# A change to a kernel

A Trainium2 kernel in raw Bass. Each change is traced through the code before it is run; then its result is given, and at the end why.

## The inputs

From the reference program:

~~~python
D_MODEL = 1024
BATCH = 1
SEQ = 256
DEPTH = 1
DILATED_PATTERNS = ((128, 1), (512, 4), (2048, 16))
N_GROUPS = len(DILATED_PATTERNS)
HEADS_PER_GROUP = 4
N_HEADS_A = N_GROUPS * HEADS_PER_GROUP
HEAD_DIM = 128
QKV_WIDTH = N_HEADS_A * HEAD_DIM
ATTN_OUT = HEADS_PER_GROUP * HEAD_DIM
CONV_DIM = D_MODEL
CONV_WIDTH = 31
D_FF = 2816
FFN_CONV_WIDTH = 3
N_BUCKETS = 32
MAX_DISTANCE = 2048
IN_WIDTH = 3 * QKV_WIDTH + 2 * CONV_DIM + 2 * D_MODEL
RMS_EPS = 1e-6
LN_EPS = 1e-5
NEG_INF = -1e30
CHUNK = 64
Q_BLOCK = 128
D_A = D_MODEL // 2
N_A = 64
H_A = D_A // N_A
LORA_W = max(32, int(round(1.8 * D_A ** 0.5 / 32)) * 32)
LORA_A = max(32, int(round(1.8 * D_A ** 0.5 / 32)) * 32)
LORA_G = max(32, int(round(0.6 * D_A ** 0.8 / 32)) * 32)
LNX_EPS = 64e-5
D_B = D_MODEL // 2
HD_B = 64
H_B = D_B // HD_B
D_FF_2 = ((8 * D_MODEL // 3 + 255) // 256) * 256
SHIFT_COLS = 3 * D_A + LORA_W + LORA_A + LORA_G
FOX_COLS = 3 * D_B + H_B
_drawn_inputs = setup_inputs
def setup_inputs(seed=0):
    out = dict(first_inputs(seed))
    for name, value in second_inputs(seed + 1).items():
        if name != "x":
            out[name + "_2"] = value
    return out
def setup_inputs(seed=0):
    import zlib
    import numpy as np
    out = dict(_drawn_inputs(seed))
    spreads = {}
    factors = {'b_gate': 7.942,
     'conv_ln_b': 3.286,
     'ffn_conv_b': 3.199,
     'ffn1_norm_2': 4.361,
     'mix_norm_2': 3.067,
     'rwkv_w_up_2': 8.0,
     'rwkv_a0_2': 8.0,
     'rwkv_k_k_2': 53.776,
     'rwkv_k_a_2': 6.026,
     'rwkv_lnx_g_2': 33.593,
     'rwkv_lnx_b_2': 64.0,
     'fox_f_bias_2': 2.793,
     'fox_q_norm_2': 8.0,
     'fox_k_norm_2': 8.0,
     'ffn2_norm_2': 4.808}
    for name, (base, spread) in spreads.items():
        noise = np.random.default_rng([zlib.crc32(name.encode()), seed]).standard_normal(out[name].shape)
        drawn = base * np.exp(spread * noise) if base else spread * noise
        out[name] = __import__('jax').numpy.asarray(drawn.astype(out[name].dtype))
    for name, factor in factors.items():
        out[name] = (out[name] * factor).astype(out[name].dtype)
    return out
~~~

## The kernel

This version passes the check below. Parts that the changes do not touch are left out, as marked.

~~~python
import math
from contextlib import ExitStack
import numpy as np
import concourse.bass as bass
from concourse import mybir
F32 = mybir.dt.float32
F32R = mybir.dt.float32r
ALU = mybir.AluOpType
ACT = mybir.ActivationFunctionType
AX = mybir.AxisListType
P = 128
T = 256
TT = T // P
D = 1024
NT = D // P
HEAD = 128
GROUPS = 3
HPG = 4
QKV = GROUPS * HPG * HEAD
# ... lines 20 to 64 left out
    def one(self, name):
        self.count[name] = self.count.get(name, 0) + 1
        return 1
def block_pair(nc, inp, out, scratch, shifted):
    ctx = ExitStack()
    with ctx:
        S = Signals(nc, ctx)
        def sb(name, shape, dt=F32):
            return ctx.enter_context(nc.sbuf_tensor(name, shape, dt))
        bank = [ctx.enter_context(nc.psum_tensor(f"bank{b}", [P, 512], F32)) for b in range(8)]
# ... lines 75 to 78 left out
        Y_hi, Y_lo = sb("Y_hi", [P, NT, T], F32R), sb("Y_lo", [P, NT, T], F32R)
# ... lines 80 to 245 left out
        q_t, k_t = region(0, GROUPS * HPG, T), region(3072, GROUPS * HPG, T)
        v_t = region(6144, TT, QKV)
        c_pad = region(9216, NT, PAD + T)
        s_t = region(9216, 2, 768)
        pT = region(9216 + 1536, 768)
        conv = region(11520, NT, T)
        gate_a = region(13568, NT, T)
        bias_t = region(15616, GROUPS * HPG, T)
# ... lines 254 to 257 left out
        table = region(13568 + 256, GROUPS, 384)
# ... lines 259 to 268 left out
        gained = region(6144, TT, D)
        ar = region(0, NCH * HT, 2 * CHUNK)
        bonus, g_out = region(2048, HT, T), region(3072, HT, T)
        b_dec, k_dec = region(4096, HT, T), region(5120, HT, T)
        r_s, k_s, v_s = region(6144, HT, T), region(7168, HT, T), region(8192, HT, T)
        kk, rate = region(9216, HT, T), region(10240, HT, T)
        dec_prev, dec_inv, dec = region(11264, HT, T), region(12288, HT, T), region(13312, HT, T)
        unshifted = region(14336, 4, T + 1)
        lora_in = region(15364, 2, T + 1)
        lora_act = region(15878, 2, T)
        lora_w = region(16390, 2, HALF)
        early = region(17414, HT, T)
        rate_scaled = b_dec
        forget = region(18440, T)
        x_inv, xt_inv = region(4096, NCH * HT, CHUNK), region(5120, NCH * HT, CHUNK)
        m_b, m_k = region(6144, NCH * HT, 2 * CHUNK), region(9216, NCH * HT, 2 * CHUNK)
        b_tok, k_tok, v_tok = (region(11264 + 1024 * j, NCH * HT, CHUNK) for j in range(3))
        half_1, half_n = region(14336, 2, 8 * CHUNK), region(15360, 2, 8 * CHUNK)
        y_t = region(14336, HT, T)
        state_t, w_s, sa_s = (region(15360 + 256 * j, HT, CHUNK) for j in range(3))
        fq, fk = region(16384, HT, T), region(17408, HT, T)
        fv = region(8192, TT, HALF)
        late_sq = region(5120, HT, T)
        gate_2a, gate_2b = region(6144, NT, T), region(9216, NT, T)
        fs_t, fpT = region(11264, 2, 512), region(12288, 512)
        forget_rows, forget_first = region(0, NH, T), region(12800, NH, P)
        mask_2 = sb("mask_2", [P, 2 * CHUNK])
        levels = sb("levels", [P, 6, CHUNK])
        eye = sb("eye", [P, CHUNK])
        resets = sb("resets", [P, T])
        causal = sb("causal", [P, T])
        small = sb("small", [P, 68])
        head_pick, head_spread = sb("head_pick", [P, 38]), sb("head_spread", [P, HT, P])
        head_rows = diag[0:64, 0, :]
        bank_of, reads, times = {}, {}, [0] * 3
        for n in [*range(A_PA), *range(B0, B_RP)]:
            bank_of[n] = n % 3
            times[n % 3] += 1
            reads[n] = times[n % 3]
        def turned_place(f, ends):
            early, late = (2, 3), (4, 5)
            if ends == B0:
                early, late = (1, 3), (4, 6)
            if ends == 0:
                return bank[1 + f % 7][:, f // 7 * T:f // 7 * T + T]
            if ends == ffn_at[2]:
                early, late = (4, 5), (6, 7)
            c = f % 4 // 2 * T
            return bank[(early, late)[f // 4][f % 2]][:, c:c + T]
        def all_read(before):
            return [max([0] + [reads[n] for n in reads if n < before and bank_of[n] == b]) for b in range(3)]
        EXP_HALF = math.exp(-0.5)
        LEVELS = 5
        FUNITS = HT * TT
        nmax = small[:, 0:4].rearrange("p (b h) -> p b h", b=2)
        den = small[:, 64:68].rearrange("p (b h) -> p b h", b=2)
        rden = small[:, 4:6]
        forget_col = small[:, 8:24].rearrange("p (t h) -> p t h", t=TT)
        dec_end = small[:, 24:40].rearrange("p (t c) -> p t c", t=HT)
        kept, q_gain = small[:, 56:60], small[:, 60:61]
        def second_constants(told, pool, g):
            g.memset(mask_2[:], 1.0).then_inc(S["pool_step"], told.one("pool_step"))
            g.memset(levels[:], 0.0).then_inc(S["pool_step"], told.one("pool_step"))
            g.memset(resets[:], 1.0).then_inc(S["pool_step"], told.one("pool_step"))
            g.memset(causal[:], 0.0).then_inc(S["pool_step"], told.one("pool_step"))
            pool.wait_ge(S["pool_step"], told.value("pool_step"))
            g.memset(resets[:, 0:T:CHUNK], 0.0).then_inc(S["pool_step"], told.one("pool_step"))
            g.affine_select(out=causal[:], in_=causal[:], compare_op=ALU.is_ge, fill=NEG, base=P,
                            pattern=[[-1, T]], channel_multiplier=1).then_inc(S["pool_step"], told.one("pool_step"))
            pool.wait_ge(S["pool_step"], told.value("pool_step"))
            g.memset(head_pick[:], 0.0).then_inc(S["pool_step"], told.one("pool_step"))
            g.memset(head_spread[:], 0.0).then_inc(S["pool_step"], told.one("pool_step"))
            pool.wait_ge(S["pool_step"], told.value("pool_step"))
            g.tensor_copy(head_pick[:, 6:8], head_ones[:, 0:P:HD]).then_inc(S["pool_step"], told.one("pool_step"))
            spread = head_spread[:, :, :].rearrange("p a (h d) -> p a h d", h=2)
            for q in range(2):
                g.affine_select(out=spread, in_=spread, compare_op=ALU.not_equal, fill=1.0, base=-32 * q,
                                pattern=[[-2, HT], [-1, 2], [0, HD]], channel_multiplier=1).then_inc(
                    S["pool_step"], told.one("pool_step"))
                pool.wait_ge(S["pool_step"], told.value("pool_step"))
            for h in range(2):
                a, b = HD * h, HD * (h + 1)
                g.tensor_copy(eye[a:b, :], ident[a:b, a:b]).then_inc(S["pool_step"], told.one("pool_step"))
                pool.wait_ge(S["pool_step"], told.value("pool_step"))
                for k in range(2):
                    v = mask_2[a:b, k * CHUNK:(k + 1) * CHUNK]
                    g.affine_select(out=v, in_=v, compare_op=ALU.is_ge, fill=0.0, base=k - 1,
                                    pattern=[[1, CHUNK]], channel_multiplier=-1).then_inc(
                        S["pool_step"], told.one("pool_step"))
                    pool.wait_ge(S["pool_step"], told.value("pool_step"))
            for n in range(LEVELS + 1):
                w = 2 ** n
                both = levels[:, n, :].rearrange("p (b t) -> p b t", t=2 * w)
                g.memset(both[:, :, w:2 * w], 1.0).then_inc(S["pool_step"], told.one("pool_step"))
                pool.wait_ge(S["pool_step"], told.value("pool_step"))
                for h in range(2):
                    v = both[HD * h:HD * (h + 1)]
                    blocks = CHUNK // (2 * w)
# ... lines 367 to 381 left out
        def pe_mixer(told, pe, state, by_columns, by_tokens, by_rows, rows_to_tokens, turn_late_half, spread):
# ... lines 383 to 519 left out
            for n in range(1, LEVELS + 1):
# ... lines 521 to 531 left out
                elif n < LEVELS:
# ... lines 533 to 595 left out
            def f_scores(it):
                t, i = divmod(it, TT)
# ... lines 598 to 609 left out
            def rwkv_rows(r, k, o0, o1):
# ... lines 611 to 614 left out
                by_rows(B_RP + r, (B_RP + r) % RING, 0, Y_hi, Y_lo, 2 * r, r == 0, r == 1,
                        part=[(k, o) for o in tiles[o0:o1]], ends=k == 1 and o1 == NT)
            f_scores(0)
            for it in range(FUNITS):
                t, i = divmod(it, TT)
# ... lines 620 to 639 left out
                elif it == 6:
# ... lines 641 to 646 left out
                for h in range(2):
                    for kb in range(i + 1):
                        b = h * (i + 1) + kb
                        c = (2 * t + h) * HD
                        mm = pe.matmul(head(bank[7], h, slice(0, P)), fv[:, kb, c:c + HD],
                                       fpT[:, b * P:(b + 1) * P], start=kb == 0, stop=kb == i)
                mm.then_inc(S["f_pv_done"], told.one("f_pv_done"))
            rwkv_rows(1, 1, 3, NT)
            for n in range(B_FP, ffn_at[2]):
                if n < B_WO:
                    r = n - B_FP
                    pe.wait_ge(S["f_out_lo"], FUNITS)
                    by_rows(n, n % RING, 4, Y_hi, Y_lo, HT + 2 * r, r == 0, r == 1, final=r == 1)
# ... lines 660 to 663 left out
        def act_mixer(told, act, a, split, spread, state):
            def copies(ready, count, dst, b, name):
                act.wait_ge(S[ready], count)
                for f in range(2):
                    done = name
                    a.activation(flat(dst[:, 8 * f:8 * f + 8, :]), bank[b + f][:, :], ACT.Copy).then_inc(
# ... lines 670 to 695 left out
            for f in range(2):
                a.activation(flat(g_out[:, 2 * f:2 * f + 2, :]), bank[6 + f][:, :], ACT.Copy).then_inc(
# ... lines 698 to 722 left out
            def v_tokens(j):
                m = B_FOX + 4 + j
                act.wait_ge(S["chunk_used"], m + 1)
                v = [a.activation(fv[:, t, 256 * j:256 * j + 256], bank[bank_of[m]][:, t * T:t * T + T],
                                  ACT.Copy, scale=rcol[:, t:t + 1]) for t in range(TT)]
                v[1].then_inc(S[f"bank{bank_of[m]}_read"], 1)
            for n in range(1, LEVELS + 1):
                if n == 4:
                    v_tokens(0)
                for f in range(2):
                    act.wait_ge(S["p1"], 2 * (n - 1) + f + 1)
                    a.activation(half_1[:, f, :], bank[4][:, :], ACT.Copy).then_inc(
# ... lines 735 to 738 left out
            for c in range(NCH):
                act.wait_ge(S["w_summed"], c + 1)
                a.activation(flat(w_s), bank[4][:, 0:T], ACT.Copy).then_inc(S["w_copied"], told.one("w_copied"))
                act.wait_ge(S["sa_summed"], c + 1)
                a.activation(flat(sa_s), bank[5][:, 0:T], ACT.Copy).then_inc(S["sa_copied"], told.one("sa_copied"))
                act.wait_ge(S["y_summed"], c + 1)
                a.activation(y_t[:, :, c * CHUNK:(c + 1) * CHUNK],
                             bank[7][:, 0:T].rearrange("p (t s) -> p t s", t=HT), ACT.Copy).then_inc(
# ... lines 747 to 769 left out
            for it in range(FUNITS):
                t, i = divmod(it, TT)
                w = 2 * P * (i + 1)
                act.wait_ge(S["f_probs_turned"], it + 1)
                a.activation(fpT[:, 0:w], bank[6][:, 0:w], ACT.Copy).then_inc(S["fpT_ready"], told.one("fpT_ready"))
                act.wait_ge(S["f_pv_done"], it + 1)
                a.activation(Y_hi[:, HT + t, i * P:(i + 1) * P], bank[7][:, 0:P], ACT.Copy).then_inc(
# ... lines 777 to 783 left out
                if it == 3:
                    act.wait_ge(S["y_ready"], 1)
                    a.activation(Y_hi[:, 0:HT, :], y_t, ACT.Copy).then_inc(S["y_hi"], told.one("y_hi"))
            for n in range(B_FP, ffn_at[2]):
# ... lines 788 to 796 left out
                for p in ((0, 1) if n == B_WO - 1 else (2, 3) if n == B_WO else ()):
                    act.wait_ge(S["mixed"], 4 + p + 1)
                    a.activation(X_hi[:, 2 * p:2 * p + 2, :], gate_2a[:, 2 * p:2 * p + 2, :], ACT.Copy).then_inc(
# ... lines 800 to 802 left out
        def dve_mixer(told, dve, v, split, diagonals, out_bank, state):
# ... lines 804 to 812 left out
            def shifted_columns(n):
# ... lines 814 to 816 left out
                v.tensor_tensor(dst, u[:, :, 0:T], u[:, :, 1:T + 1], ALU.subtract).then_inc(
# ... lines 818 to 826 left out
            v.tensor_tensor(early[:, 0:2, :], lora_in[:, :, 0:T], lora_in[:, :, 1:T + 1], ALU.subtract).then_inc(
# ... lines 828 to 872 left out
            v.tensor_tensor(nabs, nabs, z, ALU.subtract).then_inc(S["dve_step"], told.one("dve_step"))
# ... lines 874 to 999 left out
            def f_scores_in(it):
                t, i = divmod(it, TT)
# ... lines 1002 to 1007 left out
                for h in range(2):
                    v.scalar_tensor_tensor(out=fs_t[:, it % 2, h * w:h * w + w],
                                           in0=bank[4 + h][:, 0:w],
                                           scalar=forget_col[:, i, 2 * t + h:2 * t + h + 1],
                                           in1=(forget_first, forget_rows)[i][:, 2 * t + h, :], op0=ALU.subtract, op1=ALU.add).then_inc(
# ... lines 1013 to 1031 left out
            for it in range(FUNITS):
                t, i = divmod(it, TT)
# ... lines 1034 to 1042 left out
                v.tensor_tensor(Y_lo[:, HT + t, i * P:(i + 1) * P], bank[7][:, 0:P],
                                Y_hi[:, HT + t, i * P:(i + 1) * P].bitcast(F32), ALU.subtract).then_inc(
# ... lines 1045 to 1062 left out
                if it == 3:
                    dve.wait_ge(S["y_hi"], 1)
                    v.tensor_tensor(Y_lo[:, 0:HT, :], y_t, Y_hi[:, 0:HT, :].bitcast(F32), ALU.subtract).then_inc(
                        S["y_lo"], told.one("y_lo"))
            for n in range(B_FP, ffn_at[2]):
# ... lines 1068 to 1089 left out
                def mixed_low(p):
                    dve.wait_ge(S["mixed_hi"], 4 + p + 1)
                    v.tensor_tensor(X_lo[:, 2 * p:2 * p + 2, :], gate_2a[:, 2 * p:2 * p + 2, :],
                                    X_hi[:, 2 * p:2 * p + 2, :].bitcast(F32), ALU.subtract).then_inc(
# ... lines 1094 to 1106 left out
        def _(sp):
            told = Count()
            def load(n, slot, parts):
                if RING <= n < 2 * RING:
                    sp.wait_ge(S["w_lo_first"], (4, 6, 7)[n - RING])
                elif RING < n < BY_POOL + RING:
                    sp.wait_ge(S["w_lo_pool"], n - RING - 2)
                elif n >= RING:
# ... lines 1115 to 1139 left out
            sp.dma_start(heads[0:BUCKETS, 0:GROUPS * HPG], inp["rel_bias"]).then_inc(S["rest_landed"], 16)
# ... lines 1141 to 1155 left out
        UNITS = HPG * TT
        SCALE = HEAD ** -0.5
# ... lines 1158 to 1162 left out
        def _(pool):
# ... lines 1164 to 1184 left out
            g.memset(table[0:HPG], NEG).then_inc(S["pool_step"], told.one("pool_step"))
# ... lines 1186 to 1198 left out
            def split(n):
                pool.wait_ge(S["w_hi"], n + 1)
                g.tensor_tensor(w_lo[n % RING][:, :], raw[n % RING][:, :], w_hi[n % RING][:, :].bitcast(F32),
                                ALU.subtract).then_inc(S["w_lo_pool"], told.one("w_lo_pool"))
            src = bass.AP(scratch.tensor, scratch.offset + P - 1, [[384, GROUPS * HPG], [-1, P], [1, T]])
            for n in range(3, BY_POOL):
                split(n)
                if n == 7:
                    pool.wait_ge(S["table_ready"], GROUPS)
                    pool.dma_start(scratch.rearrange("g h d -> h g d"), table[0:HPG]).then_inc(S["bias_moved"], 16)
# ... lines 1209 to 1230 left out
            pool.wait_ge(S["scores_read"], GROUPS * UNITS)
# ... lines 1232 to 1235 left out
            def low_of(n):
                pool.wait_ge(S["w_hi"], n + 1)
                pool.wait_ge(S["w_lo"], n - BY_POOL)
                g.tensor_tensor(w_lo[n % RING][:, :], raw[n % RING][:, :], w_hi[n % RING][:, :].bitcast(F32),
                                ALU.subtract).then_inc(S["w_lo"], told.one("w_lo"))
            low_of(LOW_BY_POOL[0])
            pool.wait_ge(S["decay_summed"], HT)
            g.tensor_tensor(flat(dec_prev), flat(dec_inv), flat(dec), ALU.subtract).then_inc(
# ... lines 1244 to 1267 left out
        def _(act):
# ... lines 1269 to 1271 left out
            def split(n):
# ... lines 1273 to 1278 left out
                a.activation(w_hi[slot][:, :], raw[slot][:, :], ACT.Copy).then_inc(S["w_hi"], told.one("w_hi"))
# ... lines 1280 to 1305 left out
            def spread():
                state["spread"] += 1
                act.wait_ge(S["spread"], state["spread"])
                a.activation(rstd[:], bank[3][:, 0:T], ACT.Copy).then_inc(S["rstd"], told.one("rstd"))
                act.wait_ge(S["rstd"], told.value("rstd"))
            def high_part(f, gain, ends):
# ... lines 1312 to 1314 left out
                a.activation(X_hi[:, f, :], turned_place(f, ends), ACT.Copy, scale=gain_col(gain, f)).then_inc(
# ... lines 1316 to 1339 left out
            for q in range(4):
# ... lines 1341 to 1343 left out
                a.activation(w_hi[0][:, c], raw[0][:, c], ACT.Copy).then_inc(S[name], told.one(name))
                high_part(2 * q + 1, first_gain, 0)
            state["upd"] += 1
            for h in range(2):
# ... lines 1348 to 1350 left out
                a.activation(w_hi[1][:, c], raw[1][:, c], ACT.Copy).then_inc(S[name], told.one(name))
# ... lines 1352 to 1355 left out
            def feed(k):
# ... lines 1357 to 1376 left out
                def f_part(i):
# ... lines 1378 to 1380 left out
                    a.activation(flat(Y_hi[:, 2 * (i % 2):2 * (i % 2) + 2, :]), f_t, ACT.Copy).then_inc(
# ... lines 1382 to 1391 left out
                    split(b0 + 3 * i + 3)
                    f_part(i)
                    split(b0 + 3 * i + 4)
                    gate_part(i + 1)
                    split(b0 + 3 * i + 5)
                val_part(FPAIRS - 1)
                split(b0 + 33)
                f_part(FPAIRS - 1)
                split(b0 + 34)
            for n in range(A_GA):
                if n > 1:
                    split(n + 2)
                if n < A_QKV and n % 2 == 1:
                    act.wait_ge(S[f"bank{bank_of[n]}_read"], reads[n])
                    gate = glu[:, 1, n // 2 % 2, :]
                    a.activation(gate, gate, ACT.Sigmoid).then_inc(S["glu_sigmoid"], told.one("glu_sigmoid"))
                    act.wait_ge(S["glu_sigmoid"], told.value("glu_sigmoid"))
                if n >= A_QKV + 12:
                    j = n - A_QKV - 12
                    act.wait_ge(S["chunk_used"], n + 1)
                    v = [a.activation(v_t[:, t, 256 * j:256 * j + 256], bank[n % 3][:, 256 * t:256 * t + 256],
                                      ACT.Copy, scale=rcol[:, t:t + 1]) for t in range(TT)]
                    v[1].then_inc(S[f"bank{n % 3}_read"], 1)
            def exps(it):
                w = GROUPS * P * (it % TT + 1)
                act.wait_ge(S["row_max"], it + 1)
                a.activation(s_t[:, it % 2, 0:w], s_t[:, it % 2, 0:w], ACT.Exp,
                             bias=small[:, it % 2:it % 2 + 1],
                             accum_out=small[:, 2 + it % 2:3 + it % 2]).then_inc(
                    S["exp_done"], told.one("exp_done"))
            def silu_rows(r):
                if r == PW_ROWS[0]:
                    act.wait_ge(S["normed"], 1)
                for t in (2 * r, 2 * r + 1):
                    a.activation(conv[:, t, :], conv[:, t, :], ACT.Silu, bias=col("conv_ln_b", t),
                                 scale=col("conv_ln_g", t)).then_inc(S["silu"], told.one("silu"))
                act.wait_ge(S["silu"], told.value("silu"))
                dst = Y_hi if r >= 2 else X_hi
                if r == PW_ROWS[2]:
                    act.wait_ge(S["chunk_used"], A_PA)
                a.activation(dst[:, 4 + 2 * (r % 2):6 + 2 * (r % 2), :], conv[:, 2 * r:2 * r + 2, :],
                             ACT.Copy).then_inc(S["silu_hi"], told.one("silu_hi"))
            def gate_sigmoids(which):
                g, name = (gate_a, "gate_a") if which == 0 else (gate_c, "gate_c")
                for t in range(which * NT, which * NT + NT):
                    n = A_GA + t // 2
# ... lines 1438 to 1443 stand in the diff
                nb = GROUPS * (it % TT + 1)
# ... lines 1445 to 1455 stand in the diff
                        S["ln_std"], told.one("ln_std"))
                    state["norm"] += 1
                if it == 1:
                    act.wait_ge(S["centred"], 1)
                    for p in range(4):
                        square(p, flat(conv[:, 2 * p:2 * p + 2, :]))
                if it + 1 < UNITS:
                    exps(it + 1)
# ... lines 1464 to 1473 stand in the diff
                    silu_rows(PW_ROWS[0])
            split(A_GA + UNITS + 2)
            for n in range(A_PA, A_END):
                if n == A_PA:
                    for r in PW_ROWS[2:]:
                        silu_rows(r)
                if n < A_WO - 1:
                    split(n + 3)
                if n == A_PA:
                    gate_sigmoids(0)
                if n == A_PA + 1:
                    gate_sigmoids(1)
                if n == A_WO - 1 or n == A_WO:
                    for p in (0, 1) if n < A_WO else (2, 3):
                        act.wait_ge(S["mixed"], p + 1)
                        a.activation(X_hi[:, 2 * p:2 * p + 2, :], mixed_a[:, 2 * p:2 * p + 2, :], ACT.Copy).then_inc(
                            S["mixed_hi"], told.one("mixed_hi"))
                if n == A_END - 2:
                    root_table()
                if A_WO - 1 <= n < A_END - 1:
                    split(n + 3)
            post_norm(A_END)
            x_scaled("norm_ffn_pre", A_END, ffn_at[0] + 2)
            feed(0)
            post_norm(ffn_at[1])
            x_scaled("ffn1_norm_2", ffn_at[1], ffn_at[1] + 2)
            feed(1)
            root_table()
            x_scaled("mix_norm_2", B0, B0 + 2)
            act_mixer(told, act, a, split, spread, state)
            root_table()
            x_scaled("ffn2_norm_2", ffn_at[2], ffn_at[2] + 2)
            feed(2)
            root_table()
            for t in range(TT):
                root_mean(t, [(x[:, t, 512 * h:512 * (h + 1)], "x_updated", 16 + 2 * t + h + 1) for h in range(2)],
                          stat[:, 6 + t:7 + t], "post_root")
            for t in range(TT):
                act.wait_ge(S["token_rstd"], t + 1)
                act.wait_ge(S["y_gained"], 8 + 2 * t + 2)
                o = out_t[:, t, 512:1024]
                a.activation(o, o, ACT.Copy, scale=stat[:, 8 + t:9 + t]).then_inc(S["out_high"], told.one("out_high"))
        @block.vector
        def _(dve):
            told = Count()
            v = nc.vector
            state = {"column": 0, "rstd": 0, "spread": 0, "xg": 0, "ffn": 0, "squared": 0}
            def split(n):
# ... lines 1522 to 1527 left out
                v.tensor_tensor(w_lo[slot][:, :], raw[slot][:, :], w_hi[slot][:, :].bitcast(F32),
                                ALU.subtract).then_inc(S["w_lo"], told.one("w_lo"))
# ... lines 1530 to 1542 left out
            def low_part(f, gain, ends):
                dve.wait_ge(S["xg_hi"], state["xg"] * NT + f + 1)
                v.scalar_tensor_tensor(out=X_lo[:, f, :], in0=turned_place(f, ends), scalar=gain_col(gain, f),
                                       in1=X_hi[:, f, :].bitcast(F32), op0=ALU.mult, op1=ALU.subtract).then_inc(
# ... lines 1547 to 1614 left out
            def feed(k):
# ... lines 1616 to 1650 left out
                def low_part(i):
# ... lines 1652 to 1654 left out
                    v.tensor_tensor(flat(Y_lo[:, y, :]), f_t, flat(Y_hi[:, y, :]).bitcast(F32),
                                    ALU.subtract).then_inc(S["f_lo"], told.one("f_lo"))
# ... lines 1657 to 1682 left out
            def first_low(n, c, name, count):
                dve.wait_ge(S[name], count)
                v.tensor_tensor(w_lo[n][:, c], raw[n][:, c], w_hi[n][:, c].bitcast(F32), ALU.subtract).then_inc(
# ... lines 1686 to 1695 left out
            def parameters():
# ... lines 1697 to 1700 left out
                v.tensor_copy(table[0:HPG, 0, T - 1 - SPAN:T], bank[6][0:HPG, T - 1 - SPAN:T]).then_inc(
                    S["table_ready"], told.one("table_ready"))
                r = DILATION[1]
                v.tensor_copy(table[0:HPG, 1, r - 1:T:r], bank[6][0:HPG, T + r - 1:2 * T:r]).then_inc(
                    S["table_ready"], told.one("table_ready"))
                r = DILATION[2]
                v.tensor_copy(table[0:HPG, 2, r - 1:T:r], bank[5][0:HPG, r - 1:T:r]).then_inc(
# ... lines 1708 to 1722 left out
            for n in range(A_GA):
                split(n + 2)
                if n < A_QKV:
                    p = n // 2
                    dst = glu[:, n % 2, p % 2, :]
                    out_bank(n, dst.rearrange("p (m t) -> p m t", m=2))
                    if n % 2:
                        dve.wait_ge(S["glu_sigmoid"], p + 1)
                        v.tensor_tensor(c_pad[:, 2 * p:2 * p + 2, PAD:PAD + T],
                                        glu[:, 0, p % 2, :].rearrange("p (m t) -> p m t", m=2),
                                        glu[:, 1, p % 2, :].rearrange("p (m t) -> p m t", m=2), ALU.mult).then_inc(
                            S["dve_step"], told.one("dve_step"))
                        dve.wait_ge(S["dve_step"], told.value("dve_step"))
                elif n < A_QKV + 12:
                    j = n - A_QKV
                    dst = q_t if j < 6 else k_t
                    out_bank(n, dst[:, 2 * (j % 6):2 * (j % 6) + 2, :])
                if n == 2:
                    parameters()
                if n >= 2:
                    convolve(9 if n < A_QKV else 11 if n < A_QKV + 12 else 9)
            def scores_in(it):
                j, i = divmod(it, TT)
                w = P * (i + 1)
                dve.wait_ge(S["scores"], it + 1)
                if it == 0:
                    dve.wait_ge(S["bias_moved"], 48)
                if it - 1 > 0:
                    dve.wait_ge(S["probs_turned"], it - 1)
                for gr in range(GROUPS):
                    src = bank[4 + gr // 2][:, gr % 2 * T:gr % 2 * T + w]
                    v.scalar_tensor_tensor(out=s_t[:, it % 2, gr * w:gr * w + w], in0=src, scalar=SCALE,
                                           in1=bias_t[:, gr * HPG + j, T - w:T], op0=ALU.mult,
                                           op1=ALU.add).then_inc(S["scores_read"], told.one("scores_read"))
                dve.wait_ge(S["scores_read"], GROUPS * (it + 1))
                v.tensor_reduce(small[:, it % 2:it % 2 + 1], s_t[:, it % 2, 0:GROUPS * w], AX.X, ALU.max,
                                negate=True).then_inc(S["row_max"], told.one("row_max"))
            def probs_out(it):
                b, w = it % 2, GROUPS * P * (it % TT + 1)
                dve.wait_ge(S["exp_done"], it + 1)
                v.reciprocal(small[:, 4 + b:5 + b], small[:, 2 + b:3 + b]).then_inc(
                    S["dve_step"], told.one("dve_step"))
                dve.wait_ge(S["dve_step"], told.value("dve_step"))
                v.tensor_scalar(s_t[:, b, 0:w], s_t[:, b, 0:w], small[:, 4 + b:5 + b], None, ALU.mult).then_inc(
                    S["probs"], told.one("probs"))
            def silu_low(k):
                r = PW_ROWS[k]
                hi, lo = (Y_hi, Y_lo) if r >= 2 else (X_hi, X_lo)
                at = slice(4 + 2 * (r % 2), 6 + 2 * (r % 2))
# ... lines 1772 to 1777 stand in the diff
            probs_out(0)
            convolve(len(taps_left))
            split(A_GA + 2)
            for it in range(UNITS):
                n = A_GA + it
                if it == UNITS - 1:
                    silu_low(0)
# ... lines 1785 to 1798 stand in the diff
                    silu_low(1)
                    split(n + 3)
                if it == 0:
                    dve.wait_ge(S["mean_summed"], 1)
                    v.scalar_tensor_tensor(out=conv, in0=over(bank[3][:, 0:T], NT), scalar=-1.0 / D, in1=conv,
                                           op0=ALU.mult, op1=ALU.add).then_inc(S["centred"], told.one("centred"))
# ... lines 1805 to 1810 stand in the diff
                        S["normed"], told.one("normed"))
            for n in range(A_PA, A_END):
                if n < A_WO - 2:
                    split(n + 3)
                if n == A_PA:
                    silu_low(2)
                    silu_low(3)
                if n == A_AO + 1:
                    dve.wait_ge(S["gate_a"], NT)
                    dve.wait_ge(S["chunk_used"], A_PB)
                    for p in range(4):
                        v.tensor_tensor(mixed_a[:, 2 * p:2 * p + 2, :], gate_a[:, 2 * p:2 * p + 2, :],
                                        pairs(4 + p), ALU.mult).then_inc(S["attn_gated"], told.one("attn_gated"))
                    dve.wait_ge(S["gate_c"], NT)
                def gated(p):
                    if p < 3:
                        dve.wait_ge(S["pair_summed"], p + 1)
                    else:
                        dve.wait_ge(S["chunk_used"], A_WO)
                    gc = gate_c[:, 2 * p:2 * p + 2, :]
                    v.tensor_tensor(gc, gc, pairs(p), ALU.mult).then_inc(S["dve_step"], told.one("dve_step"))
                    dve.wait_ge(S["dve_step"], told.value("dve_step"))
                def mixed(p):
                    gc, mp = gate_c[:, 2 * p:2 * p + 2, :], mixed_a[:, 2 * p:2 * p + 2, :]
                    dve.wait_ge(S["attn_gated"], p + 1)
                    v.tensor_tensor(mp, mp, gc, ALU.add).then_inc(S["mixed"], told.one("mixed"))
                def mixed_low(p):
                    dve.wait_ge(S["mixed_hi"], p + 1)
                    v.tensor_tensor(X_lo[:, 2 * p:2 * p + 2, :], mixed_a[:, 2 * p:2 * p + 2, :],
                                    X_hi[:, 2 * p:2 * p + 2, :].bitcast(F32), ALU.subtract).then_inc(
                        S["mixed_lo"], told.one("mixed_lo"))
                if n == A_WO - 1 or n == A_WO:
                    p = 0 if n < A_WO else 2
                    gated(p)
                    mixed(p)
                    gated(p + 1)
                    mixed_low(p)
                    mixed(p + 1)
                    mixed_low(p + 1)
                if n == A_WO - 1:
                    split(A_WO + 1)
                if A_WO - 1 <= n < A_END - 2:
                    split(n + 3)
            post_norm(A_END, "norm_ffn_pre")
            feed(0)
            post_norm(ffn_at[1], "ffn1_norm_2")
            feed(1)
# ... lines 1858 to 1878 left out
        def _(pe):
            told = Count()
            state = {"norm": 0, "xg": 0, "diagonals": 0, "rstd": 0, "ffn": 0, "ends": 0}
            def split_ready(n):
                if isinstance(n, int) and n < 3:
                    pe.wait_ge(S["w_lo_first"], (1, 5, 7)[n])
                elif isinstance(n, int) and n < BY_POOL:
# ... lines 1886 to 1893 left out
            def by_columns(n, slot, b, fresh=None, midway=None, steps=(0, NT)):
# ... lines 1895 to 1897 left out
                for k in range(*steps):
# ... lines 1899 to 1901 left out
                    elif fresh and k == 2:
# ... lines 1903 to 1976 left out
            def turn_late_half():
# ... lines 1978 to 1980 left out
                elif state["ends"]:
# ... lines 1982 to 2024 left out
            def feed(k):
# ... lines 2026 to 2029 left out
                def body(i, at, parity, first=False):
# ... lines 2031 to 2036 left out
                        pe.wait_ge(S["val_read"], i + before)
                    by_columns(at + 3, b0 % RING, 2 * (1 - parity) + 1)
                    pe.wait_ge(S["f_lo"], i + (before + 1))
                    rows_to_tokens(at + 4, (b0 + 1) % RING, (Y_hi, Y_lo), 2 * parity, first and i == 0)
                body(0, b0, 0, first=True)
                body(1, b0 + 3, 1, first=True)
                with pe.Fori(1, (FPAIRS - 1) // 2) as h:
                    for parity in range(2):
                        body(h * 2 + parity, h * 6 + (b0 + 3 * parity), parity)
                pe.wait_ge(S["f_lo"], before + FPAIRS)
                rows_to_tokens(b0 + 32, (b0 + 32) % RING, (Y_hi, Y_lo), 0, False, ends=(ffn_at[1], B0, TOTAL)[k])
            pe.wait_ge(S["constants"], 1)
            pe.wait_ge(S["par_landed"], 16)
            pe.transpose(bank[0][:, 0:NT], gain_in, ident[0:NT, 0:NT]).then_inc(S["par_turned"], told.one("par_turned"))
            for q in range(2):
                turn_quarter(q)
            pe.wait_ge(S["par_ready"], 1)
            for n in range(A_GA):
                b = bank_of[n]
                if reads[n] - 1 > 0:
                    pe.wait_ge(S[f"bank{b}_read"], reads[n] - 1)
                if n < A_QKV + 12:
                    by_columns(n, n % RING, b, fresh=turn_late_half if n == 0 else None, midway=spread if n == 2 else None)
                else:
                    by_tokens(n, n % RING, b)
                if n == 2:
                    pe.wait_ge(S["constants"], 3)
                    pe.wait_ge(S["rest_landed"], 16 * len(staged))
                    pe.transpose(bank[5][:, T:T + P], par_in[:, 0, :], ident[:])
                    for group in range(1, 5):
                        pe.transpose(bank[7][:, (group - 1) * P:group * P], par_in[:, group, :], ident[:])
                    for g in range(GROUPS):
                        mm = pe.matmul(bank[6 - g // 2][0:HPG, g % 2 * T:g % 2 * T + T],
                                       heads[0:BUCKETS, g * HPG:g * HPG + HPG], onehot[0:BUCKETS, :], start=True,
                                       stop=True)
                    mm.then_inc(S["par_turned"], told.one("par_turned"))
            def scores(it):
                j, i = divmod(it, TT)
                if it == 0:
                    pe.wait_ge(S["tap_done"], 4 * CONV_W)
                    for b, r in enumerate(all_read(A_QKV + 12)):
                        pe.wait_ge(S[f"bank{b}_read"], r)
                else:
                    pe.wait_ge(S["scores_read"], GROUPS * it)
                for gr in range(GROUPS):
                    h = gr * HPG + j
# ... lines 2083 to 2088 stand in the diff
            scores(0)
            for it in range(UNITS):
                n = A_GA + it
                j, i = divmod(it, TT)
                pe.wait_ge(S[f"bank{bank_of[n]}_read"], reads[n] - 1)
# ... lines 2094 to 2101 stand in the diff
                    mm = pe.transpose(bank[6 + b // 4][:, b % 4 * P:b % 4 * P + P],
                                      s_t[:, it % 2, b * P:(b + 1) * P], ident[:])
                mm.then_inc(S["probs_turned"], told.one("probs_turned"))
# ... lines 2105 to 2110 stand in the diff
                    by_rows(A_PA, A_PA % RING, 0, Y_hi, Y_lo, 4, True, False, part=[(0, o) for o in tiles[:6]],
                            ends=False)
                if it == 0:
                    pe.wait_ge(S["tiles_added"], 1)
                    pe.matmul(bank[3][:, 0:T], ones[:, :], sq[:, 1, 0:T], start=True, stop=False)
                    pe.wait_ge(S["tap_done"], NT * CONV_W)
                    for t in range(6, NT):
                        mm = pe.matmul(bank[3][:, 0:T], ones[:, :], conv[:, t, :], start=False, stop=t == NT - 1)
                    mm.then_inc(S["mean_summed"], told.one("mean_summed"))
                    for b, r in enumerate(all_read(A_GA)):
                        pe.wait_ge(S[f"bank{b}_read"], r)
                if it == 2:
                    pe.wait_ge(S["centred"], 1)
                    pe.wait_ge(S["tiles_added"], 2)
                    for h in range(2):
                        for m in range(2):
                            c = slice(m * T + h * P, m * T + (h + 1) * P)
# ... lines 2128 to 2140 stand in the diff
                    if k == 0:
                        for b, c in enumerate(all_read(A_PA)):
                            pe.wait_ge(S[f"bank{b}_read"], c)
                    pe.wait_ge(S["silu_lo"], k + 1)
                    if k == 0:
                        by_rows(n, n % RING, 0, Y_hi, Y_lo, 4, True, False, part=[(0, o) for o in tiles[6:]],
                                ends=False)
                        by_rows(n, n % RING, 0, Y_hi, Y_lo, 4, True, False, part=[(1, o) for o in range(NT)])
                    else:
                        by_rows(n, n % RING, 0, Y_hi, Y_lo, 4 + 2 * k, False, False)
                elif n < A_PB:
                    r = n - A_AO
                    pe.wait_ge(S["attn_lo"], UNITS)
                    by_rows(n, n % RING, 4, Y_hi, Y_lo, 2 * r, r == 0, r == 1)
                elif n < A_WO:
                    r = n - A_PB
                    pe.wait_ge(S["silu_lo"], 2 + r + 1)
                    by_rows(n, n % RING, 0, X_hi, X_lo, 4 + 2 * r, False, r == 1, final=r == 1)
                else:
                    r = n - A_WO
                    pe.wait_ge(S["mixed_lo"], r + 1)
                    rows_to_tokens(n, n % RING, (X_hi, X_lo), 2 * r, r == 0, A_END if r == 3 else None)
            turn_by_tokens(A_END)
            feed(0)
            turn_by_tokens(ffn_at[1])
            feed(1)
            pe_mixer(told, pe, state, by_columns, by_tokens, by_rows, rows_to_tokens, turn_late_half, spread)
            feed(2)
_OUTS = [((1, 256, 1024), 'float32')]
def kernel(**inputs):
    import numpy as _np
    import concourse.bacc as _bacc
    from concourse import mybir as _mybir
    from concourse.bass_utils import run_bass_kernel_spmd as _run
    nc = _bacc.Bacc("TRN2", target_bir_lowering=False, num_devices=1)
    arrays, args = {}, {}
    for name in inputs:
        a = _np.ascontiguousarray(inputs[name])
        arrays[f"in_{name}_dram"] = a
        args[name] = nc.dram_tensor(f"in_{name}_dram", a.shape, _mybir.dt.from_np(a.dtype), kind="ExternalInput").ap()
    shape, dtype = _OUTS[0]
    out = nc.dram_tensor("out_0_dram", shape, _mybir.dt.from_np(_np.dtype(dtype)), kind="ExternalOutput").ap()
    scratch = nc.dram_tensor("bias_by_distance", (GROUPS, HPG, 384), F32, kind="Internal").ap()
    shifted = nc.dram_tensor("bias_by_query", (GROUPS * HPG, P, T), F32, kind="Internal").ap()
    block_pair(nc, args, out, scratch, shifted)
    r = _run(nc, [arrays], core_ids=[0])
    return r.results[0]["out_0_dram"]
~~~

## The check

Each version is built for the chip and then run in the instruction-level simulator with its race detector on. The run must end, and the outputs must be finite and agree with the reference within bounds. A version can fail by a data race, a semaphore race, a deadlock, NaN or inf, wrong values, a read of memory that it has not written, or a refusal by the build. The simulator fills memory that was never written with NaN and refuses most reads of bytes that still belong to an earlier tile.

## Change 1, to the kernel above

~~~diff
--- before.py
+++ after.py
@@ -1438,6 +1438,11 @@
                     act.wait_ge(S[f"bank{bank_of[n]}_read"], reads[n])
                     a.activation(g[:, t % NT, :], g[:, t % NT, :], ACT.Sigmoid,
                                  bias=col("b_gate", t)).then_inc(S[name], told.one(name))
+            def attn_high(it):
+                j, i = divmod(it, TT)
+                act.wait_ge(S["pv_done"], it + 1)
+                a.activation(Y_hi[:, j, i * P:(i + 1) * P], bank[7][:, 256:384], ACT.Copy).then_inc(
+                    S["attn_hi"], told.one("attn_hi"))
             exps(0)
             split(A_GA + 2)
             for it in range(UNITS):
@@ -1445,11 +1450,15 @@
                 act.wait_ge(S["probs_turned"], it + 1)
                 if it == 0:
                     act.wait_ge(S["tap_done"], NT * CONV_W)
+                if it == UNITS - 1:
+                    attn_high(it - 1)
                 if nb > 4:
                     a.activation(pT[:, 512:nb * P], bank[7][:, 0:(nb - 4) * P], ACT.Copy).then_inc(
                         S["act_step"], told.one("act_step"))
                 k = min(nb, 4) * P
                 a.activation(pT[:, 0:k], bank[6][:, 0:k], ACT.Copy).then_inc(S["pT_ready"], told.one("pT_ready"))
+                if 0 < it < UNITS - 1:
+                    attn_high(it - 1)
                 if it == 3:
                     act.wait_ge(S["sq_used"], 4 * state["norm"] + 4)
                     a.activation(ln_std, bank[3][:, 0:T], ACT.Sqrt, bias=eps[:, 1:2], scale=1.0 / D).then_inc(
@@ -1464,10 +1473,7 @@
                 else:
                     split(A_GA + UNITS + 1)
                     silu_rows(PW_ROWS[1])
-                j, i = divmod(it, TT)
-                act.wait_ge(S["pv_done"], it + 1)
-                a.activation(Y_hi[:, j, i * P:(i + 1) * P], bank[7][:, 256:384], ACT.Copy).then_inc(
-                    S["attn_hi"], told.one("attn_hi"))
+                    attn_high(it)
                 if it < UNITS - 2:
                     split(A_GA + it + 3)
                 if it == UNITS - 2:
@@ -1772,6 +1778,12 @@
                 dve.wait_ge(S["silu_hi"], k + 1)
                 v.tensor_tensor(lo[:, at, :], conv[:, 2 * r:2 * r + 2, :], hi[:, at, :].bitcast(F32),
                                 ALU.subtract).then_inc(S["silu_lo"], told.one("silu_lo"))
+            def attn_low(it):
+                j, i = divmod(it, TT)
+                dve.wait_ge(S["attn_hi"], it + 1)
+                v.tensor_tensor(Y_lo[:, j, i * P:(i + 1) * P], bank[7][:, 256:384],
+                                Y_hi[:, j, i * P:(i + 1) * P].bitcast(F32), ALU.subtract).then_inc(
+                    S["attn_lo"], told.one("attn_lo"))
             assert all(t >= 6 for t, _ in taps_left)
             scores_in(0)
             convolve(3)
@@ -1785,14 +1797,13 @@
                 out_bank(n, (gate_a if it < 4 else gate_c)[:, 2 * (it % 4):2 * (it % 4) + 2, :])
                 if it + 1 < UNITS:
                     scores_in(it + 1)
+                if it > 0:
+                    attn_low(it - 1)
+                if it + 1 < UNITS:
                     probs_out(it + 1)
                 if it == UNITS - 1:
                     split(n + 2)
-                j, i = divmod(it, TT)
-                dve.wait_ge(S["attn_hi"], it + 1)
-                v.tensor_tensor(Y_lo[:, j, i * P:(i + 1) * P], bank[7][:, 256:384],
-                                Y_hi[:, j, i * P:(i + 1) * P].bitcast(F32), ALU.subtract).then_inc(
-                    S["attn_lo"], told.one("attn_lo"))
+                    attn_low(it)
                 if it < UNITS - 2:
                     split(n + 3)
                 if it == UNITS - 1:
@@ -1805,6 +1816,7 @@
                 if it == 3:
                     dve.wait_ge(S["ln_std"], 1)
                     v.reciprocal(ln_std, ln_std).then_inc(S["dve_step"], told.one("dve_step"))
+                if it == 4:
                     dve.wait_ge(S["dve_step"], told.value("dve_step"))
                     dve.wait_ge(S["centred"], 1)
                     v.tensor_tensor(conv, conv, over(ln_std, NT), ALU.mult).then_inc(
@@ -2083,6 +2095,18 @@
                     mm = pe.matmul(bank[4 + gr // 2][:, gr % 2 * T:gr % 2 * T + P * (i + 1)],
                                    q_t[:, h, i * P:(i + 1) * P], k_t[:, h, 0:P * (i + 1)], start=True, stop=True)
                 mm.then_inc(S["scores"], told.one("scores"))
+            def weigh_values(it):
+                j, i = divmod(it, TT)
+                nb = GROUPS * (i + 1)
+                pe.wait_ge(S["pT_ready"], it + 1)
+                if it > 0:
+                    pe.wait_ge(S["attn_lo"], it)
+                for b in range(nb):
+                    gr, kb = divmod(b, i + 1)
+                    h = gr * HPG + j
+                    mm = pe.matmul(bank[7][:, 256:384], v_t[:, kb, h * HEAD:(h + 1) * HEAD],
+                                   pT[:, b * P:(b + 1) * P], start=b == 0, stop=b == nb - 1)
+                mm.then_inc(S["pv_done"], told.one("pv_done"))
             last_gate = bank_of[A_GA + 7]
             free_first = [3] + [b for b in range(3) if b != last_gate] + [last_gate]
             tiles = [2 * b + m for b in free_first for m in range(2)]
@@ -2094,8 +2118,10 @@
                 by_columns(n, n % RING, bank_of[n])
                 if it == 0:
                     pe.wait_ge(S["tap_done"], 6 * CONV_W)
+                elif it < UNITS - 1:
+                    weigh_values(it - 1)
                 else:
-                    pe.wait_ge(S["attn_lo"], it)
+                    pe.wait_ge(S["pT_ready"], it)
                 pe.wait_ge(S["probs"], it + 1)
                 nb = GROUPS * (i + 1)
                 for b in range(nb):
@@ -2105,6 +2131,7 @@
                 if it + 1 < UNITS:
                     scores(it + 1)
                 else:
+                    weigh_values(it - 1)
                     for b in free_first[1:3]:
                         pe.wait_ge(S[f"bank{b}_read"], all_read(A_PA)[b])
                     pe.wait_ge(S["silu_lo"], 1)
@@ -2128,13 +2155,7 @@
                             pe.matmul(bank[3][:, h * P:(h + 1) * P], ones[:, :], sq[:, 0, c], start=m == 0,
                                       stop=m == 1).then_inc(S["sq_used"], told.one("sq_used"))
                     state["norm"] += 1
-                pe.wait_ge(S["pT_ready"], it + 1)
-                for b in range(nb):
-                    gr, kb = divmod(b, i + 1)
-                    h = gr * HPG + j
-                    mm = pe.matmul(bank[7][:, 256:384], v_t[:, kb, h * HEAD:(h + 1) * HEAD],
-                                   pT[:, b * P:(b + 1) * P], start=b == 0, stop=b == nb - 1)
-                mm.then_inc(S["pv_done"], told.one("pv_done"))
+            weigh_values(UNITS - 1)
             for n in range(A_PA, A_END):
                 if n < A_AO:
                     k = n - A_PA
~~~

### Trace

**1. Hunks in order.**
- ACT: new `attn_high(it)` waits `pv_done`, copies `bank[7][:, 256:384]` to `Y_hi` and increments `attn_hi`.
- ACT: `attn_high(it - 1)` comes after the pT copies for it 1..6, and before them at it 7.
- ACT: the old per-trip copy is gone; `attn_high(7)` sits in the last-trip `else`.
- DVE: new `attn_low(it)` reads bank 7 and `Y_hi`, writes `Y_lo` and increments `attn_lo`. It is one trip late, between `scores_in(it + 1)` and `probs_out(it + 1)`; `attn_low(7)` ends the last trip.
- DVE: the `conv` scaling by `ln_std` moves from it 3 to it 4.
- PE: new `weigh_values(it)` reads `v_t` and `pT` and writes bank 7 columns 256:384. It runs before the transposes of it+1 for units 0..5, after the transposes of 7 for unit 6, and after the loop for unit 7.
- PE: the `attn_lo` wait before the transposes is replaced.

**2. Counts.** UNITS = 4·2 = 8. `attn_high` is called for 0..5 in trips 1..6, then 6 and 7 in trip 7: eight increments in order. `attn_low` covers 0..6 in trips 1..7, plus 7. `weigh_values` covers 0..5 in PE trips 1..6, 6 in trip 7, and 7 afterwards. Each increment is issued by one engine in unit order, so waits of `it + 1` name the right unit. Later waits `attn_lo >= UNITS` are reachable.

**3. Is the single pT overwritten while PE reads it?** ACT writes pT for unit 1 after `probs_turned` 2. PE issues transposes(1) after weigh_values(0), and the Trainium skill's TensorE page says matmuls complete in program order, so unit 0's reads are over. Middle trip, it 4: weigh_values(3), then transposes(4), then `probs_turned` 5. In trip 7 the transposes come first, so `probs_turned` 8 alone does not protect pT(6). There ACT runs `attn_high(6)` before its copies, which waits `pv_done` 7. That wait orders the overwrite.

**4. Do transposes overwrite unread bank 6 or 7 bytes?** weigh_values(it-1) waits `pT_ready` it before the transposes of trips 1..6. Trip 7 has its own `pe.wait_ge(S["pT_ready"], it)`, value 7. The bank 7 copy precedes the bank 6 copy on ACT's FIFO, so the count covers both.

**5. Bank 7, PE against readers, trips 1..6.** Odd units have nb = 6 and put blocks 4 and 5 in bank 7 columns 0:256. In trip 3, weigh_values(2) waits `attn_lo` 2, so both readers of unit 1 are finished. PE then writes result 2 and transposes 3. ACT waits `probs_turned` 4, copies, and only then reads result 2; DVE follows on `attn_hi` 3. PE next touches bank 7 in weigh_values(3), after `attn_lo` 3 and `pT_ready` 4. No PE write overlaps a read.

**6. Bank 7 in trip 7.** Transposes(7) write it without any `attn_lo` wait. Could attn_low(5) still be reading? PE waits `probs` 8, which comes from `probs_out(7)` in DVE trip 6, placed after `attn_low(5)`. DVE is a strict FIFO, and `probs_out` has further waits and instructions between. `attn_low(5)` itself waited `attn_hi` 6, covering ACT's read. Transposes(7) are therefore ordered. weigh_values(6) then writes bank 7 while ACT is held at `pv_done` 7. weigh_values(7) needs `pT_ready` 8 and `attn_lo` 7, so all earlier readers are done.

**7. ACT against DVE on bank 7 in trip 7.** ACT increments `attn_hi` to 7 and goes straight to `a.activation(pT[:, 512:nb * P], bank[7][:, 0:(nb - 4) * P], ...)`. DVE's `attn_low(6)` waits for the same 7 and reads `bank[7][:, 256:384]`. Nothing orders these two reads. For trips 1..6 they cannot meet, since ACT's next bank 7 access needs transposes that follow PE's `attn_lo` wait. Here they can. The bytes differ and neither access writes, but the Trainium skill's PSUM page counts reads against reads on one bank and quadrant as a collision. This is a real exposure on the chip. Whether the detector reports two reads is not settled by the printed lines. The passing code's `turned_place` puts f and f+2 in one bank, with `high_part` on ACT and `low_part` on DVE; three lines of `high_part` that might order them are left out.

**8. Deadlock, trip 3.** PE transposes(3) need `probs` 4 from DVE trip 2. weigh_values(2) needs `attn_lo` 2, also DVE trip 2, and `pT_ready` 3, ACT trip 2. ACT trip 3 needs `probs_turned` 4 and `pv_done` 3, both issued. DVE scores_in(4) needs `scores` 5, after the transposes; attn_low(2) needs `attn_hi` 3. `exps(4)` follows and releases probs_out(4). No cycle appears.

**9. Deadlock, last trip.** `attn_high(6)` waits on weigh_values(6), which needs `attn_lo` 6 from DVE trip 6. PE issues it before the wait on `silu_lo` 1. DVE's silu_low(0) depends on ACT's trip 6 `silu_rows`, already issued, and precedes attn_low(6). by_rows(A_PA) uses the chunk A_GA+8 split in DVE trip 5. weigh_values(7) follows, then attn_high(7), then attn_low(7). It drains.

**10. s_t and small.** scores_in(it+1) still waits `probs_turned` it, so the alternate half of `s_t` has been transposed. Its `small` column was consumed by an exp whose `exp_done` was waited earlier. Moving attn_low between scores_in and probs_out touches neither.

**11. Weight splits on ACT.** The old pv_done wait preceded `split(A_GA + it + 3)`, which reuses chunk A_GA+it's slot. Trip it still waits `probs_turned` it+1, and those transposes follow `by_columns(n, ...)` on PE, so the slot has been read.

**12. Delayed normalisation.** `ln_std` is inverted in trip 3 and read in trip 4 after the current `dve_step` value. `normed` is first needed by `silu_rows(PW_ROWS[0])` in ACT trip 6, so order holds. DVE trip 4 writes the first rows of `gate_c` beforehand; the placements of `ln_std` and `gate_c` are left out, so an overlap can be neither shown nor excluded.

**13. Operands.** The moved instructions keep their old shapes and memories. `attn_low` has one PSUM and one SBUF tensor input, which is legal. The accumulation start still clears bank 7's bits only after transposed data is complete, and clears no data.

**14. Weighing.** Values, counts and progress should hold. The riskiest new access is ACT's pT(7) write, closed by `pv_done` 7 inside `attn_high(6)`. The remaining doubt is the unordered read pair of step 7, a bank conflict if the detector counts two reads; the unseen `ln_std` placement is a smaller one. The forecast is a narrow pass, with B the likeliest failure.

Verdict before the run: it passes the check (chance of passing: 60 in 100).

### Result

The version failed with a data race.

~~~text
PsumBankConflict: PSUM bank conflict (core 0): DVE READ(bank7) and the earlier Activation READ(bank7) both use PSUM bank 7, partitions 0-31, and nothing orders them: the earlier instruction is Activation instruction #111 and engine DVE is only synchronized with Activation instructions through #110.
Prior Instruction I-968 : ACT Activation out=[dt.float32@arena_set+11264:[[18700, 128], [1, 256]]] in=[dt.float32@bank7_set:[[512, 128], [1, 256]], 0, 1, 0] func=ActivationFunctionType.Copy  update:S[act_step]++1
Current Instruction I-2870 : DVE TensorTensor wait:S[attn_hi]>=7 out=[dt.float32r@Y_lo_set+768:[[2048, 128], [1, 128]]] in=[dt.float32@bank7_set+256:[[512, 128], [1, 128]], dt.float32@Y_hi_set+768:[[2048, 128], [1, 128]]] op=AluOpType.subtract  update:S[attn_lo]++1
~~~

## Trying a fix

Step 7 found it. ACT #111 is trip 7's pT copy of bank 7 columns 0:256; I-2870 is `attn_low(6)`, whose `attn_hi` >= 7 reaches only #110, `attn_high(6)`. The repair can hold that copy until `attn_lo` reaches 7; earlier trips get this through PE.

~~~diff
--- before.py
+++ after.py
@@ -1453,4 +1453,5 @@
                 if it == UNITS - 1:
                     attn_high(it - 1)
+                    act.wait_ge(S["attn_lo"], it)
                 if nb > 4:
                     a.activation(pT[:, 512:nb * P], bank[7][:, 0:(nb - 4) * P], ACT.Copy).then_inc(
~~~

The seventh `attn_lo` increment is `attn_low(6)`, so its read ends before the copy. DVE reaches it after `silu_low(0)` and `out_bank`, needing nothing ACT issues later; `split(n + 2)` comes afterwards, so no cycle. Increment 8 needs `attn_hi` 8, behind the new wait, so the count is safe. Other bank 7 pairs are ordered. What remains is wrong values if `gate_c` overlaps `ln_std`, whose placements are unprinted; a pass is likelier. Chance of passing: 87 in 100.

The patched version passed the check.

The run confirms that nothing else in the version fails the check, with the move of the `conv` scaling kept; the patched version was not run on a chip. The patch cures the fault, because the wait orders DVE's read before ACT's copy. It gives up the overlap of those two accesses, and ACT's bank 6 copy of that trip, queued behind, waits too. Whether `gate_c` and `ln_std` overlap is still not shown directly.

## Why change 1 failed

In the passing kernel PE ran `pe.wait_ge(S["attn_lo"], it)`, value 7, before the last transposes, whose `probs_turned` releases the copy. Change 1 replaced that wait with `pT_ready`.

The deciding rule is in the message and in the Trainium skill's PSUM page: two engines may not use one bank and quadrant together, reads against reads included. By the page, an overlap on the chip raises `PSUM_COLLISION` and mostly returns wrong data to the colliding readers.

The trace in hindsight. Step 7 found the exact pair and the missing order, and cited the rule that reads against reads collide. It went wrong by leaving "Whether the detector reports two reads is not settled by the printed lines" open and leaning on `turned_place`, although it admitted that lines of `high_part` that might order those reads were left out. An analogy of unknown ordering says nothing about the check. The check's text lists a data race as a failure without naming bank conflicts, but the PSUM page reports ScalarE-read with VectorE-read measured as a collision.

Step 14 then ranked a demonstrated unordered pair below a pass, where the bank conflict of step 7 should have come first. Its choice of the pT(7) write as the riskiest access was also wrong: `pv_done` 7 does close that write, but the bank 7 read of the same trip's copy was not ordered against DVE's. The doubt of step 12 over `ln_std` did not show: the patched version keeps that move and passed.

Two smaller statements are also wrong. Step 1 says that `attn_low(7)` ends the last trip, but `silu_low(1)` and `split(n + 3)` follow it there. Step 7 says that for trips 1..6 the next bank 7 access of ACT needs transposes that follow PE's `attn_lo` wait. For `attn_low(5)` that reason fails, because the last transposes come before PE's wait for `attn_lo` 6. That pair is ordered through `probs` 8, as in step 6, since ACT waits `probs_turned` 8 first, and again by `attn_high(6)`: its `pv_done` 7 comes from `weigh_values(6)`, which PE starts only after `attn_lo` 6. The counts of step 2 hold.

To carry over. When a change removes a wait that held back the next use of a PSUM bank, check each bank and 32-partition quadrant for accesses of two different engines left unordered, reads against reads and disjoint columns included, especially in a last trip whose order differs. Treat such a pair as a fault.
